# A change to a kernel

A Trainium2 kernel in Tile. Each change is traced through the code before it is run; then its result is given, and at the end why.

## The inputs

From the reference program:

~~~python
D_MODEL = 1024
BATCH = 1
SEQ = 512
DEPTH = 1
SSD_EXPAND = 2
D_INNER = SSD_EXPAND * D_MODEL
SSD_HEAD_DIM = 64
SSD_HEADS = D_INNER // SSD_HEAD_DIM
SSD_GROUPS = 8
D_STATE = 128
SSD_CONV = 4
SSD_CHUNK = 128
SSD_CONV_DIM = D_INNER + 2 * SSD_GROUPS * D_STATE
SSD_NORM_GROUP = D_INNER // SSD_GROUPS
ATTN_WINDOWS = (128, 512, 2048)
ATTN_DILATIONS = (1, 4, 16)
ATTN_N_GROUPS = 3
ATTN_HEADS_PER_GROUP = 8
ATTN_HEAD_DIM = 64
ATTN_BLOCK = 128
ATTN_WIDTH = ATTN_N_GROUPS * ATTN_HEADS_PER_GROUP * ATTN_HEAD_DIM
ATTN_OUT = ATTN_HEADS_PER_GROUP * ATTN_HEAD_DIM
D_FF = 2816
FFN_CONV = 3
EPS = 1e-6
IN_WIDTHS = (D_INNER, SSD_CONV_DIM, SSD_HEADS, ATTN_WIDTH, ATTN_WIDTH, ATTN_WIDTH, D_MODEL, D_MODEL)
IN_SPLITS = tuple(sum(IN_WIDTHS[:i + 1]) for i in range(len(IN_WIDTHS) - 1))
D_IN_PROJ = sum(IN_WIDTHS)
kernel_name = 'hybrid_ssd_dilated_attn_block'
_drawn_inputs = setup_inputs
def setup_inputs(seed: int = 0) -> dict:
    key = jax.random.key(seed)
    ks = jax.random.split(key, 20)
    f32 = jnp.float32
    def dense(k, shape, fan_in):
        return jax.random.normal(k, shape, f32) * fan_in ** -0.5
    def gain(k, shape):
        return 1.0 + 0.05 * jax.random.normal(k, shape, f32)
    x = jax.random.normal(ks[0], (BATCH, SEQ, D_MODEL), f32)
    norm1_g = gain(ks[1], (DEPTH, D_MODEL))
    w_in = dense(ks[2], (DEPTH, D_MODEL, D_IN_PROJ), D_MODEL)
    ssd_conv_w = dense(ks[3], (DEPTH, SSD_CONV, SSD_CONV_DIM), SSD_CONV)
    ssd_conv_b = 0.02 * jax.random.normal(ks[4], (DEPTH, SSD_CONV_DIM), f32)
    dt0 = jnp.exp(jax.random.uniform(ks[5], (DEPTH, SSD_HEADS), f32, math.log(1e-3), math.log(1e-1)))
    dt_bias = dt0 + jnp.log(-jnp.expm1(-dt0))
    a_log = jnp.log(jax.random.uniform(ks[6], (DEPTH, SSD_HEADS), f32, 1.0, 16.0))
    d_skip = 1.0 + 0.1 * jax.random.normal(ks[7], (DEPTH, SSD_HEADS), f32)
    ssd_norm_g = gain(ks[8], (DEPTH, D_INNER))
    w_ssd_proj = dense(ks[9], (DEPTH, D_INNER, D_MODEL), D_INNER)
    q_norm_g = gain(ks[10], (DEPTH, ATTN_HEAD_DIM))
    k_norm_g = gain(ks[11], (DEPTH, ATTN_HEAD_DIM))
    w_attn_proj = dense(ks[12], (DEPTH, ATTN_OUT, D_MODEL), ATTN_OUT)
    w_out = dense(ks[13], (DEPTH, D_MODEL, D_MODEL), D_MODEL)
    norm2_g = gain(ks[14], (DEPTH, D_MODEL))
    w_up = dense(ks[15], (DEPTH, D_MODEL, 2 * D_FF), D_MODEL)
    ffn_conv_w = dense(ks[16], (DEPTH, FFN_CONV, 2 * D_FF), FFN_CONV)
    ffn_conv_b = 0.02 * jax.random.normal(ks[17], (DEPTH, 2 * D_FF), f32)
    w_down = dense(ks[18], (DEPTH, D_FF, D_MODEL), D_FF)
    return {'x': x, 'norm1_g': norm1_g, 'w_in': w_in, 'ssd_conv_w': ssd_conv_w, 'ssd_conv_b': ssd_conv_b,
            'dt_bias': dt_bias, 'a_log': a_log, 'd_skip': d_skip, 'ssd_norm_g': ssd_norm_g,
            'w_ssd_proj': w_ssd_proj, 'q_norm_g': q_norm_g, 'k_norm_g': k_norm_g,
            'w_attn_proj': w_attn_proj, 'w_out': w_out, 'norm2_g': norm2_g, 'w_up': w_up,
            'ffn_conv_w': ffn_conv_w, 'ffn_conv_b': ffn_conv_b, 'w_down': w_down}
def setup_inputs(seed=0):
    import zlib
    import numpy as np
    out = dict(_drawn_inputs(seed))
    spreads = {}
    factors = {'ssd_conv_b': 3.782, 'q_norm_g': 8.0, 'k_norm_g': 8.0, 'ffn_conv_b': 4.343}
    for name, (base, spread) in spreads.items():
        noise = np.random.default_rng([zlib.crc32(name.encode()), seed]).standard_normal(out[name].shape)
        drawn = base * np.exp(spread * noise) if base else spread * noise
        out[name] = __import__('jax').numpy.asarray(drawn.astype(out[name].dtype))
    for name, factor in factors.items():
        out[name] = (out[name] * factor).astype(out[name].dtype)
    return out
~~~

## The kernel

This version passes the check below. Parts that the changes do not touch are left out, as marked.

~~~python
from contextlib import ExitStack
import concourse.bass as bass
import concourse.tile as tile
from concourse import mybir
from concourse.masks import make_identity
from concourse._compat import with_exitstack
F32 = mybir.dt.float32
F32R = mybir.dt.float32r
AF = mybir.ActivationFunctionType
ALU = mybir.AluOpType
AX = mybir.AxisListType
PSUM = bass.MemoryType.PSUM
DRAM = bass.MemoryType.DRAM
P = 128
S = 512
NT = S // P
D = 1024
KD = D // P
EPS = 1e-6
NEG = -1.0e30
# ... lines 21 to 28 stand in the diff
NF = DFF // P
@with_exitstack
def kernel_body(
    ctx: ExitStack,
    tc: tile.TileContext,
    x, norm1_g, w_in, ssd_conv_w, ssd_conv_b, dt_bias, a_log, d_skip, ssd_norm_g,
    w_ssd_proj, q_norm_g, k_norm_g, w_attn_proj, w_out, norm2_g, w_up,
    ffn_conv_w, ffn_conv_b, w_down, out,
):
    nc = tc.nc
    x, out = x[0], out[0]
    w_in, w_ssd_proj, w_attn_proj, w_out, w_up, w_down = (
        w[0] for w in (w_in, w_ssd_proj, w_attn_proj, w_out, w_up, w_down))
    def stt(o, a, s, b, op0, op1):
        nc.vector.scalar_tensor_tensor(o, a, s, b, op0=op0, op1=op1)
    def pool(name, side="left", bufs=1):
        return tc.tile_pool(name=name, bufs=bufs, side=side, reuse_waits="tile")
    cp = ctx.enter_context(pool("const"))
    wp = ctx.enter_context(pool("weights"))
    pp = ctx.enter_context(tc.tile_pool(name="psum", bufs=1, space=PSUM))
    dp = ctx.enter_context(tc.tile_pool(name="dram", bufs=1, space=DRAM))
    def bank(tag, name):
        return pp.tile([P, 512], F32, tag=tag, name=name, bufs={"mm": 4, "tr": 2, "aux": 2}[tag])
    def chan_piece(w, c0, n, k0=0, nk=KD):
        return w[k0 * P:(k0 + nk) * P, c0:c0 + n].rearrange("(k p) c -> p k c", p=P)
    pieces = []
    def v_pieces(g):
        return [chan_piece(w_in, V0 + g * 512, 512, k, 2) for k in range(0, KD, 2)]
    pieces += v_pieces(0)
    pieces += [chan_piece(w_in, c0 + g * 512 + j * P, P) for g in range(3) for c0 in (Q0, K0) for j in range(4)]
    pieces += v_pieces(1) + v_pieces(2)
    for g in range(8):
        pieces += [chan_piece(w_in, c, P) for c in (
            B0 + g * P, C0 + g * P, XS0 + g * 256, XS0 + g * 256 + P, Z0 + g * 256, Z0 + g * 256 + P)]
    pieces += [chan_piece(w_in, c0 + m * P, P) for c0 in (GS0, GA0) for m in range(KD)]
    pieces += [chan_piece(w_attn_proj, m * 256, 256, 0, 4) for m in range(4)]
    pieces += [chan_piece(w_ssd_proj, m * 512, 512, k, 2) for m in range(2) for k in range(0, 16, 2)]
    pieces += [chan_piece(w_out, n * 512, 512, k, 2) for n in range(2) for k in range(0, KD, 2)]
    first_up = len(pieces)
    pieces += [chan_piece(w_up, i * DFF + m * P, P) for m in range(NF) for i in range(2)]
    pieces += [chan_piece(w_down, n * 512, 512, k, 2) for k, n in
               ((0, 1), (2, 1), (4, 1), (0, 0), (2, 0), (14, 0), (4, 0), (16, 0), (18, 0), (20, 0))]
    raws, made = [], []
    used = [0]
    marks = {}
    def load_piece():
        n = len(raws)
        raw = wp.tile([P, pieces[n].shape[1], pieces[n].shape[2]], F32, tag="raw", name=f"raw{n}", bufs=3)
        nc.sync.dma_start(raw, pieces[n])
        raws.append(raw)
    def make_piece():
        n = len(made)
        if n == len(pieces):
            return
        if n == len(raws):
            load_piece()
        raw, shape = raws[n], list(raws[n].shape)
        hi = wp.tile(shape, F32R, tag="whi", name=f"whi{n}", bufs=3)
        lo = wp.tile(shape, F32R, tag="wlo", name=f"wlo{n}", bufs=3)
        nc.scalar.copy(hi, raw)
        marks["lo"] = nc.vector.tensor_sub(lo, raw, hi.bitcast(F32))
        made.append((hi, lo))
    def prefetch(n=2):
        while len(made) < min(used[0] + n, len(pieces)):
            make_piece()
    def next_piece(ahead=1):
        i = used[0]
        used[0] += 1
        while len(made) < min(i + 1 + ahead, len(pieces)):
            make_piece()
        return made[i]
    sides = []
    def tick():
        for s in list(sides):
# ... lines 103 to 105 left out
            try:
                s[1] = (next(s[0]) or 1) - 1
            except StopIteration:
                sides.remove(s)
    def start(gen, wait=0):
        sides.append([gen, wait])
    def finish():
        while sides:
            tick()
    def mm_chan(ps, w, xh, xl, c=0, n=P, nk=KD, t0=0, nt=S, ticks=True, lo_first=False):
# ... lines 116 to 125 left out
    ctx.enter_context(tc.manual_schedule(engines={mybir.EngineType.PE}))
    ident = cp.tile([P, P], F32, tag="ident", name="ident")
    make_identity(nc, ident)
# ... lines 129 to 136 left out
    triu = cp.tile([P, P], F32, tag="triu", name="triu")
    nc.gpsimd.affine_select(out=triu, in_=ones, pattern=[[1, P]], compare_op=ALU.is_ge,
# ... lines 139 to 153 left out
    acs = cp.tile([P, NT, 32], F32, tag="acs", name="acs")
    dtt = cp.tile([P, NT, 32], F32, tag="dtt", name="dtt")
    dtd = cp.tile([P, NT, 32], F32, tag="dtd", name="dtd")
    cdec = cp.tile([P, NT, 32], F32, tag="cdec", name="cdec")
# ... lines 158 to 167 left out
    comb = comb_cm.__enter__()
    hT_cm = pool("hT")
    hT = hT_cm.__enter__()
# ... lines 171 to 175 left out
    yp = yp_cm.__enter__()
    ysb = yp.tile([P, 16, S], F32, tag="ysb", name="ysb")
    def wide(b):
        return ysb[:, b:b + 2, :].rearrange("p a b -> p (a b)")
    def rstd(ss, rs, n):
        nc.vector.tensor_scalar(ss, ss, 1.0 / n, EPS, op0=ALU.mult, op1=ALU.add)
        return nc.gpsimd.tensor_tensor(rs, ss, nhalf.broadcast_to(tuple(ss.shape)) if ss.shape[1] > 1 else nhalf, op=ALU.pow)
    def transpose_half(hn, t, half, name, oh, ol):
        ps = bank("tr", f"tr_{name}{t}_{half}")
        for k in range(4):
            kk = half * 4 + k
            nc.tensor.transpose(ps[:, k * P:(k + 1) * P], hn[:, kk * P:(kk + 1) * P], ident)
        p3 = ps.rearrange("p (k t) -> p k t", k=4)
        o = (slice(None), slice(half * 4, half * 4 + 4), slice(t * P, (t + 1) * P))
        nc.scalar.copy(oh[o], p3)
        return lambda: nc.vector.tensor_sub(ol[o], p3, oh[o].bitcast(F32))
    gbr = ysb[0:1, 14:16, :].rearrange("p a b -> p (a b)")
    nc.sync.dma_start(gbr, norm1_g)
    for t in range(NT):
# ... lines 195 to 197 left out
    def warm(n, name):
        ps = bank("tr", f"ps_warm{name}")
# ... lines 200 to 202 left out
    def gain(i):
        ps = bank("aux", f"ps_gb{i}")
        nc.tensor.matmul(ps, ones[0:1, :], gbr[:, i * 512:(i + 1) * 512], start=True, stop=True)
        gb1.append(ps)
# ... lines 207 to 216 left out
    def first_scale(t, half):
        c = slice(half * 512, (half + 1) * 512)
# ... lines 219 to 224 left out
    def params():
        r1, r2, r3, r4 = (ysb[:n, 12, i * P:(i + 1) * P] for i, n in enumerate((128, 111, 88, 44)))
        dskr = ysb[:, 13, 0:32]
# ... lines 228 to 239 left out
        yield 4
        ps = bank("tr", "ps_sc")
        o = 0
        for r, n in ((r1, 128), (r2, 111), (r3, 88), (r4, 44)):
            nc.tensor.transpose(ps[:, o:o + n], r, ident[:n, :n])
            o += n
        nc.vector.tensor_copy(sc[:, :371], ps[:, :371])
        with tc.issue_after(marks["pow"].ins):
# ... lines 248 to 250 left out
            for i in range(2):
                c = slice(i * 64, (i + 1) * 64)
                nc.gpsimd.tensor_copy(dsk[c, :], dskr[c].rearrange("p (b i) -> p i b", i=2)[:, i, :])
    def time_steps():
        def small(i):
            return ysb[:, 13, i * P:(i + 1) * P] if i < 4 else ysb[:, 15, (i - 4) * P:(i - 3) * P]
        wdt = ysb[:, 14, 0:256].rearrange("p (k c) -> p k c", k=KD)
# ... lines 258 to 260 left out
        yield 8
# ... lines 262 to 266 left out
        yield 1
        ps = bank("aux", "ps_dt")
# ... lines 269 to 272 left out
        dtr = ysb[0:64, 12, :]
        nc.scalar.activation(dtr, ps[:64, :], AF.Identity, bias=dtb, scale=1.0)
        yield 2
        ps = bank("aux", "ps_dtT")
        for c in range(NT):
            nc.tensor.transpose(ps[:, c * 64:(c + 1) * 64], dtr[:, c * P:(c + 1) * P], ident[:64, :64])
        v, e, r, s_, s2, h = (small(i) for i in range(6))
        dt4 = ps[:, :256].rearrange("p (c i h) -> p i c h", c=NT, i=2)
        v3 = v.rearrange("p (c h) -> p c h", c=NT)
# ... lines 282 to 285 left out
        yield 1
# ... lines 287 to 291 left out
        yield 1
# ... lines 293 to 295 left out
        yield 1
        nc.vector.tensor_scalar(v, v, 0.0, None, op0=ALU.max)
        dt2 = dtt.rearrange("p c h -> p (c h)")
        stt(dt2, h, 2.0, v, ALU.mult, ALU.add)
        av = small(6)
        stt(av.rearrange("p (c h) -> p c h", c=NT), dtt, -1.0, abc.unsqueeze(1).broadcast_to((P, NT, 32)),
            ALU.mult, ALU.mult)
        yield 5
        ps = bank("aux", "ps_acs")
        nc.tensor.matmul(ps[:, 0:P], triu, av, start=True, stop=True)
# ... lines 306 to 313 left out
        nc.vector.tensor_mul(dtd.rearrange("p c h -> p (c h)"), dt2, dd)
        nc.scalar.activation(ea, acs2, AF.Exp)
        yield 2
        ps = bank("aux", "ps_acsT")
        nc.tensor.transpose(ps[:, 0:P], acs2, ident)
        nc.tensor.transpose(ps[:, P:2 * P], ea, ident)
        at = ysb[:, 14, 256:512].rearrange("p (j l) -> p j l", j=2)
        nc.vector.tensor_copy(at, ps[:, :2 * P].rearrange("p (j l) -> p j l", j=2))
        for j, scr in enumerate((scr_a, scr_e)):
            for c in range(NT):
                nc.sync.dma_start(scr[:, c * P:(c + 1) * P], at[c * 32:(c + 1) * 32, j, :])
# ... lines 325 to 327 left out
    aa = aa_cm.__enter__()
    ab_cm = pool("attn_b", side="right")
    ab = ab_cm.__enter__()
    mneg = aa.tile([P, 5, P], F32, tag="mneg", name="mneg")
    def masks():
        for j in range(4):
            nc.vector.tensor_scalar(mneg[:, j, :], (triu, tril)[j % 2], -NEG, NEG, op0=ALU.mult, op1=ALU.add)
        res4 = aa.tile([P, 4], F32, tag="res4", name="res4")
        nc.vector.reduce_sum(res4, ident.rearrange("p (a b) -> p b a", b=4), axis=AX.X)
        nc.vector.tensor_mul(mneg[:, 4, :].rearrange("p (a b) -> p a b", b=4),
                             tril.rearrange("p (a b) -> p a b", b=4),
                             res4.unsqueeze(1).broadcast_to((P, 32, 4)))
        nc.vector.tensor_scalar(mneg[:, 4, :], mneg[:, 4, :], -NEG, NEG, op0=ALU.mult, op1=ALU.add)
        yield 1
    start(masks(), 3)
    kts = [(aa, ab)[i].tile([P, 4, S], F32, tag=f"kt{i}", name=f"kt{i}") for i in range(2)]
    vts = [(aa, ab)[i].tile([P, NT, 512], F32, tag=f"vt{i}", name=f"vt{i}") for i in range(2)]
    qts = [(aa, ab)[i].tile([P, 4, S], F32, tag=f"qt{i}", name=f"qt{i}") for i in range(2)] + [ysb[:, 0:4, :]]
    sts = [comb.tile([P, NT, 2, 8], F32, tag=f"st{g}", name=f"st{g}") for g in range(3)]
# ... lines 347 to 350 left out
    def proj_tok(g, name, fin, first=False):
        pss = [bank("mm", f"ps_{name}{b}") for b in range(NT)]
# ... lines 353 to 358 left out
        if first:
            used[0] = 2
            with tc.manual_schedule(engines={mybir.EngineType.DVE, mybir.EngineType.Activation}):
# ... lines 362 to 408 left out
        for kq in range(3 if first else 0, 4):
            w = next_piece()
            for b in range(NT):
# ... lines 412 to 418 left out
    def proj_chan(g, which):
        nm = f"{which}_{g}"
        dest = kts[g % 2] if which else qts[g]
        sq = []
        for j in range(4):
            w = next_piece()
            ps = bank("mm", f"ps_qk{nm}_{j}")
            mm_chan(ps, w, hh, hl)
            o = dest[:, j, :]
            if g == 0:
                nc.scalar.copy(o, ps)
            else:
                nc.scalar.copy(o.rearrange("p (q i) -> p q i", q=4), ps.rearrange("p (i q) -> p q i", q=4))
            tick()
            sq.append(ab.tile([P, S], F32, tag="qsq", name=f"qsq{nm}_{j}", bufs=4))
            nc.scalar.activation(sq[j], o, AF.Square)
        start(norm_heads(which, g, dest, sq), 1)
    def norm_heads(which, g, dest, sq):
        nm = f"{which}_{g}"
        scr = scr_q[2 * g + which]
        ps = bank("aux", f"ps_hs{nm}")
        for j in range(4):
            nc.tensor.matmul(ps[j * 32:(j + 1) * 32, :], heads, sq[j], start=True, stop=True)
        hs = ab.tile([P, S], F32, tag="hs", name=f"hs{nm}", bufs=1)
        nc.scalar.activation(hs, ps, AF.Identity, bias=epsb, scale=1.0 / 64)
        for j in range(4):
            nc.gpsimd.dma_start(scr[0, 2 * j:2 * j + 2, :], hs[j * 32:j * 32 + 2, :])
        rv = ab.tile([P, 32], F32, tag="hrv", name=f"hrv{nm}", bufs=1)
        nc.gpsimd.dma_start(rv, scr[0].rearrange("h (p c) -> (h p) c", c=32))
        nc.gpsimd.tensor_tensor(rv, rv, nhalf.broadcast_to((P, 32)), op=ALU.pow)
# ... lines 449 to 453 left out
        yield 12
        for i in range(2):
# ... lines 456 to 458 left out
            if i == 0:
                yield 1
    pv = {}
    def chain(g, j, b, nb):
        nm = f"{g}_{j}_{b}"
        qt, kt, vt, st = qts[g], kts[g % 2], vts[g % 2], sts[g]
        blocks, w = [], 0
        for q in range(b, b + nb):
            nk = 2 if (g == 0 and q > 0) else 1
            blocks.append((q, nk, w))
            w += nk * P
        pss = [bank(tag, f"ps_s{nm}_{h}") for h, tag in enumerate(("mm", "mm") if g == 0 else ("aux", "tr"))]
        for q, nk, o in blocks:
            for h in range(2):
                hp = slice(h * 64, (h + 1) * 64)
# ... lines 474 to 476 left out
        for h in range(2):
            s = aa.tile([P, 512], F32, tag="s", name=f"s{nm}_{h}", bufs=6)
            ss.append(s)
# ... lines 480 to 482 left out
            else:
                nc.vector.tensor_add(s.rearrange("p (r k) -> p r k", k=P), pss[h].rearrange("p (r k) -> p r k", k=P),
                                     mneg[:, (1, 4)[g - 1]].unsqueeze(1).broadcast_to((P, nb, P)))
            if blocks[0][1] == blocks[-1][1]:
                nc.vector.reduce_max(st[:, b:b + nb, 0, 2 * j + h],
                                     s.rearrange("p (r k) -> p r k", r=nb), axis=AX.X, negate=True)
            else:
                for q, nk, o in blocks:
                    nc.vector.reduce_max(st[:, q, 0, 2 * j + h:2 * j + h + 1], s[:, o:o + nk * P], axis=AX.X, negate=True)
            for q, nk, o in blocks:
                nc.scalar.activation(s[:, o:o + nk * P], s[:, o:o + nk * P], AF.Exp,
                                     bias=st[:, q, 0, 2 * j + h:2 * j + h + 1],
                                     accum_out=st[:, q, 1, 2 * j + h:2 * j + h + 1])
        pts = []
        for h in range(2):
            if g == 0:
                if h == 0:
                    yield 4
            else:
                yield LAG if h == 0 else 1
            pst = bank("tr", f"ps_pt{nm}_{h}")
            for o in range(0, w, P):
                nc.tensor.transpose(pst[:, o:o + P], ss[h][:, o:o + P], ident)
            pt = aa.tile([P, 512], F32, tag="pt", name=f"pt{nm}_{h}", bufs=4)
            nc.scalar.copy(pt[:, :w], pst[:, :w])
            pts.append(pt)
        yield PVLAG
        if b == 0:
            pv[g, j] = bank("aux", f"ps_pv{g}_{j}")
        pso = pv[g, j]
        for q, nk, o in blocks:
            for h in range(2):
                for kb in range(nk):
                    nc.tensor.matmul(pso[h * 64:(h + 1) * 64, q * P:(q + 1) * P],
                                     vt[:, q - nk + 1 + kb, (2 * j + h) * 64:(2 * j + h + 1) * 64],
                                     pts[h][:, o + kb * P:o + (kb + 1) * P], start=(kb == 0), stop=(kb == nk - 1))
        if b + nb == NT:
            o = ysb[:, 4 + 4 * g + j, :]
            if g == 0:
                nc.vector.tensor_copy(o, pso)
            else:
                nc.vector.tensor_copy(o.rearrange("p (i q) -> p q i", q=4), pso.rearrange("p (q i) -> p q i", q=4))
            if j == 3:
                for c in range(NT):
                    dst = (stat[c * P:(c + 1) * P, g, :] if g == 0 else
                           stat.rearrange("(i q) g s -> q i g s", q=4)[c, :, g, :])
                    nc.sync.dma_start(dst, st[:, c].rearrange("p a h -> p (a h)"))
                if g == 2:
                    start(combine(), COMB)
    def launch(g):
        nb = 2 if g == 0 else 4
        for j in range(4):
            for b in range(0, NT, nb):
                start(chain(g, j, b, nb))
                yield 2
    def combine():
        st = comb.tile([P, NT, 3, 2, 8], F32, tag="cst", name="cst")
        nc.sync.dma_start(st, stat.rearrange("(t p) g (a h) -> p t g a h", p=P, a=2))
        yield 1
        mx = comb.tile([P, NT, 8], F32, tag="mx", name="mx")
        nc.vector.tensor_tensor(mx, st[:, :, 0, 0, :], st[:, :, 1, 0, :], op=ALU.min)
        nc.vector.tensor_tensor(mx, mx, st[:, :, 2, 0, :], op=ALU.min)
        f = comb.tile([P, NT, 3, 8], F32, tag="f", name="f")
        for g in range(3):
            nc.vector.tensor_sub(f[:, :, g, :], mx, st[:, :, g, 0, :])
        nc.scalar.activation(f, f, AF.Exp)
        den = comb.tile([P, NT, 8], F32, tag="den", name="den")
        tmp = comb.tile([P, NT, 3, 8], F32, tag="tmp", name="tmp")
        for g in range(3):
            nc.vector.tensor_mul(tmp[:, :, g, :], f[:, :, g, :], st[:, :, g, 1, :])
        nc.vector.tensor_add(den, tmp[:, :, 0, :], tmp[:, :, 1, :])
        nc.vector.tensor_add(den, den, tmp[:, :, 2, :])
        nc.vector.reciprocal(den, den)
# ... lines 556 to 562 stand in the diff
        nc.vector.tensor_copy(ft, ps[:24, :])
        nc.sync.dma_start(scr_f, ft)
        yield 2
        fbs = {}
        def load(j, g):
            fbs[j, g] = comb.tile([P, S], F32, tag="fb", name=f"fb{j}_{g}", bufs=3)
            for i in range(2):
                r = g * 8 + 2 * j + i
                nc.sync.dma_start(fbs[j, g][i * 64:(i + 1) * 64, :], scr_f[r, :].partition_broadcast(64))
        for g in range(3):
            load(0, g)
        yield 2
        for j in range(4):
            acc = ysb[:, 4 + j, :]
            for g in range(3):
                num = ysb[:, 4 + 4 * g + j, :]
                nc.vector.tensor_mul(num, num, fbs[j, g])
                if g > 0:
                    nc.vector.tensor_add(acc, acc, num)
                if j < 3:
# ... lines 583 to 589 stand in the diff
        def keep_v(b, ps):
            marks["v"] = nc.scalar.copy(vts[g % 2][:, b, :], ps)
        proj_tok(g, f"v{g}_", keep_v, g == 0)
    proj_v(0)
    for g in range(3):
        for which in (0, 1):
            proj_chan(g, which)
        if g == 0:
            start(launch(0), LAUNCH[0])
    for g in (1, 2):
# ... lines 600 to 613 stand in the diff
            hs = slice(4 * g, 4 * g + 4)
            bc = late["b"].tile([P, 4, S], F32, tag="bc", name=f"bc_{g}", bufs=2)
            nc.sync.dma_start(bc, scr_a[hs, :].partition_broadcast(P))
            eb = late["b"].tile([P, 2, S], F32, tag="eb", name=f"eb_{g}", bufs=2)
            for i in range(2):
                nc.sync.dma_start(eb[i * 64:(i + 1) * 64],
                                  scr_e[hs, :].rearrange("(b i) l -> i b l", i=2)[i].partition_broadcast(64))
            decay[g] = bc, eb
    def ssd_side(g, bct, xst, zs, at):
# ... lines 623 to 673 stand in the diff
                nc.vector.tensor_copy(prev[:, 0], p3)
            else:
# ... lines 676 to 717 stand in the diff
            banks.append(bank("mm", f"ps_ssd{g}_{i}"))
            mm_chan(banks[i], w, hh, hl)
            if (g, i) == (0, 1):
                ab_cm.__exit__(None, None, None)
                late["a"] = sa_cm.__enter__()
                branch_tiles(0)
            if (g, i) != (0, 0):
# ... lines 725 to 737 stand in the diff
                aa_cm.__exit__(None, None, None)
                ap = ap_cm.__enter__()
                for k in "hl":
                    merged[k] = ap.tile([P, 4, S], F32R, tag="a" + k, name="a" + k)
                sb_cm = pool("ssd_b", side="right")
# ... lines 743 to 757 stand in the diff
        gate(m, early[m // 2][:, m % 2, :])
    finish()
    sb_cm.__exit__(None, None, None)
    gp_cm = pool("gates", side="right")
    gp = gp_cm.__enter__()
    gt = gp.tile([P, 16, S], F32, tag="gt", name="gt")
    for i in range(3):
        nc.gpsimd.tensor_copy(gt[:, 2 * i:2 * i + 2, :], early[i])
    sa_cm.__exit__(None, None, None)
    sqs, rrs = {}, {}
    nl_cm = pool("late")
    nl = nl_cm.__enter__()
    def squares(n):
        for g in range(4 * n, 4 * n + 4):
            sqs[g] = nl.tile([P, 2, S], F32, tag="sq", name=f"sqn{g}", bufs=4)
            nc.scalar.activation(sqs[g], ysb[:, 2 * g:2 * g + 2, :], AF.Square)
            nc.gpsimd.tensor_add(sqs[g][:, 0, :], sqs[g][:, 0, :], sqs[g][:, 1, :])
    def norm_sums(n):
        ps = bank("aux", f"ps_n{n}")
        for i in range(4):
            nc.tensor.matmul(ps[i * 32:(i + 1) * 32, :], ones[:, 0:32], sqs[4 * n + i][:, 0, :], start=True, stop=True)
        vv = nl.tile([P, S], F32, tag="vv", name=f"vv{n}", bufs=2)
        nc.scalar.activation(vv, ps, AF.Identity, bias=epsb, scale=1.0 / 256)
        for i in range(4):
            nc.gpsimd.dma_start(scr_v[4 * n + i:4 * n + i + 1, :], vv[i * 32:i * 32 + 1, :])
        rv = nl.tile([P, 16], F32, tag="rv", name=f"rv{n}", bufs=2)
        nc.gpsimd.dma_start(rv, scr_v[4 * n:4 * n + 4].rearrange("h (p c) -> (h p) c", c=16))
        nc.gpsimd.tensor_tensor(rv, rv, nhalf.broadcast_to((P, 16)), op=ALU.pow)
        nc.gpsimd.dma_start(scr_r[4 * n:4 * n + 4].rearrange("h (p c) -> (h p) c", c=16), rv)
        for g in range(4 * n, 4 * n + 4):
            rrs[g] = nl.tile([P, S], F32, tag="rr", name=f"rr{g}", bufs=8)
            nc.gpsimd.dma_start(rrs[g], scr_r[g].partition_broadcast(P))
    def normed(g):
        with tc.issue_after(marks["lo"].ins):
            for b in (2 * g, 2 * g + 1):
                stt(ysb[:, b, :], ysb[:, b, :], sc[:, GS + b:GS + b + 1], rrs[g], ALU.mult, ALU.mult)
    for m in range(6, 16):
        if m in (6, 8):
            squares((m - 6) // 2)
        gate(m, gt[:, m, :])
        if m in (7, 9):
            norm_sums((m - 7) // 2)
# ... lines 800 to 805 stand in the diff
            m = 2 * m2 + j
            ps = bank("mm", f"ps_ap{m}")
            mm_chan(ps, w, merged["h"], merged["l"], c=j * P, nk=4)
# ... lines 809 to 814 stand in the diff
    mp = mp_cm.__enter__()
    mh = mp.tile([P, KD, S], F32R, tag="mh", name="mh")
    ml = mp.tile([P, KD, S], F32R, tag="ml", name="ml")
    with pool("ysplit") as sp:
        splits = {}
        def split_y(n):
            if n not in splits and n < 16:
                splits[n] = []
                for k in range(2):
                    b = (n % 8) * 2 + k
                    yh = sp.tile([P, S], F32R, tag="yh", name=f"yh{n}_{k}", bufs=6)
                    yl = sp.tile([P, S], F32R, tag="yl", name=f"yl{n}_{k}", bufs=6)
                    nc.scalar.copy(yh, ysb[:, b, :])
                    nc.vector.tensor_sub(yl, ysb[:, b, :], yh.bitcast(F32))
                    splits[n].append((yh, yl))
            return splits.get(n)
        for m4 in range(2):
            pss = [bank("mm", f"ps_sp{m4}_{j}") for j in range(4)]
            for k2 in range(8):
                hi, lo = next_piece()
                ys = split_y(8 * m4 + k2)
                split_y(8 * m4 + k2 + 1)
                for j in range(4):
                    if j == 2:
                        prefetch()
                    cs = slice(j * P, (j + 1) * P)
                    for i, (w, xi) in enumerate(((hi, 0), (hi, 1), (lo, 0))):
                        for k in range(2):
                            nc.tensor.matmul(pss[j], w[:, k, cs], ys[k][xi],
                                             start=(k2 == 0 and i == 0 and k == 0),
                                             stop=(k2 == 7 and i == 2 and k == 1))
            for j in range(4):
                m = m4 * 4 + j
                nc.vector.tensor_mul(gt[:, m, :], gt[:, m, :], pss[j])
                nc.vector.tensor_add(gt[:, m, :], gt[:, m, :], gt[:, 8 + m, :])
                nc.scalar.copy(mh[:, m, :], gt[:, m, :])
                nc.vector.tensor_sub(ml[:, m, :], gt[:, m, :], mh[:, m, :].bitcast(F32))
    gp_cm.__exit__(None, None, None)
    ap_cm.__exit__(None, None, None)
    yp_cm.__exit__(None, None, None)
    act_cm = pool("act", side="right")
    actp = act_cm.__enter__()
    act = actp.tile([P, NF, S], F32, tag="act", name="act")
    h2_cm = pool("h2", side="right")
    h2p = h2_cm.__enter__()
    h2h = h2p.tile([P, KD, S], F32R, tag="h2h", name="h2h")
    h2l = h2p.tile([P, KD, S], F32R, tag="h2l", name="h2l")
    x1_cm = pool("x1", side="right")
    n2 = x1_cm.__enter__()
    x1 = n2.tile([P, NT, D], F32, tag="x1", name="x1")
    x1d = dp.tile([S, D], F32, tag="x1d", name="x1d")
    nc.sync.dma_start(x1, x.rearrange("(t p) d -> p t d", p=P))
    def mm_tok(xs, nk, name, fin, last, ahead=lambda k: None):
        pss = [bank("mm", f"ps_{name}{b}") for b in range(NT)]
        def part(b, k0, w):
            for j, (ww, i) in enumerate(((w[0], 0), (w[0], 1), (w[1], 0))):
                for k in range(2):
                    nc.tensor.matmul(pss[b], xs(k0 + k, i)[:, b * P:(b + 1) * P], ww[:, k, :],
                                     start=(k0 == 0 and j == 0 and k == 0),
                                     stop=(k0 == nk - 2 and j == 2 and k == 1))
        for k0 in range(0, nk - 2 * last, 2):
            w = next_piece()
            for b in range(NT):
                part(b, k0, w)
                if b == 1:
                    ahead(k0 + 2)
                    prefetch()
        ws = [next_piece(0) for i in range(last)]
        for i in range(1, last):
            ahead(nk - 2 * last + 2 * i)
        def ending(b):
            for i, w in enumerate(ws):
                part(b, nk - 2 * last + 2 * i, w)
# ... lines 888 to 891 left out
        for b in range(NT):
# ... lines 893 to 895 left out
    sums = n2.tile([P, NT, 2], F32, tag="sums", name="sums")
    def add_x1(nh, b, ps):
        cs = slice(nh * 512, (nh + 1) * 512)
        nc.vector.tensor_add(x1[:, b, cs], x1[:, b, cs], ps)
        junk = n2.tile([P, 512], F32, tag="junk", name=f"junk{nh}_{b}", bufs=2)
        nc.scalar.activation(junk, x1[:, b, cs], AF.Square, accum_out=sums[:, b, nh:nh + 1])
# ... lines 902 to 910 left out
    def second_scale(b, half):
        c = slice(half * 512, (half + 1) * 512)
        stt(hn2[b][:, c], x1[:, b, c], rs2[b], gb2[:, c], ALU.mult, ALU.mult)
    tr2 = {}
    def second_t(b, tag="tr"):
        for half in range(2):
            ps = bank(tag, f"tr_h{b}_{half}")
            for k in range(4):
                kk = half * 4 + k
                nc.tensor.transpose(ps[:, k * P:(k + 1) * P], hn2[b][:, kk * P:(kk + 1) * P], ident)
            tr2[b, half] = p3 = ps.rearrange("p (k t) -> p k t", k=4)
            o = (slice(None), slice(half * 4, half * 4 + 4), slice(b * P, (b + 1) * P))
            nc.scalar.copy(h2h[o], p3)
    def second_l(b):
        for half in range(2):
            o = (slice(None), slice(half * 4, half * 4 + 4), slice(b * P, (b + 1) * P))
# ... lines 927 to 931 left out
    def quad(kh, th):
        return (slice(None), slice(4 * kh, 4 * kh + 4), slice(th * H, (th + 1) * H))
# ... lines 934 to 936 left out
    def f_copy(b):
        for half, f in enumerate(((f11, f12), (f21, f22))[b // 2]):
            nc.scalar.copy(f[:, :, b % 2 * P:(b % 2 + 1) * P], tr2[b, half])
    W = {}
    raw_tag = [0]
    def load_up(m):
        if 2 <= m < NF:
            W[m] = {}
            for i in range(2):
# ... lines 946 to 948 left out
                t = wp.tile(list(src.shape), F32, tag="whi" if own else "raw", name=f"rawup{m}_{i}", bufs=3)
                nc.sync.dma_start(t, src)
                W[m]["gu"[i]] = t
    def lo_half(k):
        return (slice(None), slice(4 * k, 4 * k + 4), slice(None))
# ... lines 954 to 973 left out
    def cast(m, x):
# ... lines 975 to 978 left out
        hi = p.tile(list(src.shape), F32R, tag=tag + "hi", name=f"uhi{x}_{m}", bufs=n)
        lo = p.tile(list(src.shape), F32R, tag=tag + "lo", name=f"ulo{x}_{m}", bufs=n)
        nc.scalar.copy(hi, src)
# ... lines 982 to 1001 left out
    def sum_1(m):
        if fast(m):
            tsum[m] = gu.tile([P, 3, H], F32, tag="ts", name=f"ts{m}", bufs=1)
            nc.scalar.copy(tsum[m][:, 0], ba[m]["a"][:, :H])
# ... lines 1006 to 1010 left out
    def sum_u(m):
        if fast(m):
            ua[m] = gu.tile([P, S], F32, tag="ua", name=f"ua{m}", bufs=1)
            nc.vector.tensor_add(ua[m].rearrange("p (a t) -> p a t", a=2), tsum[m][:, 1:3],
                                 ba[m]["b"][:, H:].unsqueeze(1).broadcast_to((P, 2, H)))
# ... lines 1016 to 1044 left out
    up_cm = tc.manual_schedule(engines={mybir.EngineType.DVE, mybir.EngineType.Activation, mybir.EngineType.Pool})
    up_cm.__enter__()
# ... lines 1047 to 1054 left out
    ps = ending(2)
# ... lines 1056 to 1062 left out
    ps = ending(3)
    mp_cm.__exit__(None, None, None)
    pre_cm = pool("pre")
    pre = pre_cm.__enter__()
    ss_cm = pool("sums")
    ssp = ss_cm.__enter__()
# ... lines 1069 to 1076 left out
    up0 = [bank("mm", f"ps_u0_{i}") for i in range(2)]
# ... lines 1078 to 1082 left out
    wu.append(next_piece(0))
# ... lines 1084 to 1086 left out
    second_t(3, "aux")
    second_l(3)
    x1_cm.__exit__(None, None, None)
    wx_cm = pool("wx")
    wx = wx_cm.__enter__()
    wx.tile([P, 80], F32, tag="pad", name="wxpad")
    gu_cm = pool("gu")
    gu = gu_cm.__enter__()
    for i in range(2):
        mm_chan(up0[i], wu[i], h2h, h2l, t0=256, nt=256, ticks=False, lo_first=True)
    def split_s(i, src):
        nc.scalar.copy(sh[:, i], src)
# ... lines 1099 to 1104 left out
    up1 = [bank("mm", f"ps_u1_{i}") for i in range(2)]
# ... lines 1106 to 1130 left out
    def split_act(k, p, tag, bufs):
        t = p.tile([P, 2, S], F32R, tag=tag, name=f"{tag}{len(asp)}_{k}", bufs=bufs)
        nc.scalar.copy(t[:, 0, :], act[:, k, :])
        nc.vector.tensor_sub(t[:, 1, :], act[:, k, :], t[:, 0, :].bitcast(F32))
        return t
    for m in range(2, NF):
# ... lines 1137 to 1140 left out
        if fast(m):
            ba[m] = {k: bank(t, f"ps_u{k}{m}") for k, t in (("a", "mm"), ("b", "mm"), ("c", "aux"), ("d", "tr"))}
            steps = [(lambda p=p: product(m, *p)) for p in PRODUCTS]
        else:
            pss = [bank(t, f"ps_u{m}_{i}") for i, t in enumerate(("aux", "tr"))]
# ... lines 1146 to 1219 left out
    h2_cm.__exit__(None, None, None)
    dn_cm = pool("down", side="right")
    dn = dn_cm.__enter__()
# ... lines 1223 to 1234 left out
    gu_cm.__exit__(None, None, None)
    wx_cm.__exit__(None, None, None)
    ss_cm.__exit__(None, None, None)
    chain_cm = pool("chain")
    chp = chain_cm.__enter__()
    xb_cm = pool("x1b", side="right")
    x1b = xb_cm.__enter__().tile([P, NT, D], F32, tag="x1b", name="x1b")
# ... lines 1242 to 1246 left out
    sums = [[chp.tile([P, 2, 512], F32, tag=f"c{j}{i}", name=f"c{j}_{i}") for i in range(4)] for j in range(2)]
# ... lines 1248 to 1258 left out
    def form_s(x):
        k, i = x.split("_")
# ... lines 1261 to 1271 left out
    def prepare(x):
        k, i = x.split("_")
# ... lines 1274 to 1284 left out
        if k in NEEDS and f"{NEEDS[k]}_{i}" not in formed:
            form_s(f"{NEEDS[k]}_{i}")
# ... lines 1287 to 1291 left out
        else:
            j, more = CHAIN[k]
            hi = wp.tile([P, 2, 512], F32R, tag="whi", name=f"dhi{x}", bufs=3)
            lo = wp.tile([P, 2, 512], F32R, tag="wlo", name=f"dlo{x}", bufs=3)
            nc.scalar.copy(hi, sums[j][i])
# ... lines 1297 to 1302 left out
        nc.scalar.copy(t[:, 0], src)
        nc.vector.tensor_sub(t[:, 1], src, t[:, 0].bitcast(F32))
        ready[x] = w, t
    def add(ps, b, n, sign=1, last=False):
# ... lines 1307 to 1313 left out
    TAGS = {"A": ("mm", 4), "B": ("mm", 4), "a": ("aux", 2), "b": ("aux", 2), "c": ("tr", 2)}
    banks, begun = {}, set()
    def products(x, only=None):
        k = x.split("_")[0]
        bs = SETS[k]
        if bs not in banks:
            banks[bs] = [bank(TAGS[bs][0], f"ps_d{bs}{b}") for b in range(TAGS[bs][1])]
        pss = banks[bs]
        if k in "AB":
            w = ready[x]
            i = int(x.split("_")[1])
# ... lines 1325 to 1330 left out
        for b, ps, xs in todo:
# ... lines 1332 to 1340 left out
    def adds(*l):
        def run():
            for bs, b, blk, n, sign, last in l:
                add(banks[bs][b], blk, n, sign, last)
# ... lines 1345 to 1368 left out
    for n, x in enumerate(ORDER):
        if n + 2 < len(ORDER):
            prepare(ORDER[n + 2])
        if x == "P2_2":
            for b in range(2):
                products("P2_2", b)
                products("P2_3", b)
                add(banks["B"][b], b, 0, 1, 1)
# ... lines 1377 to 1380 left out
    up_cm.__exit__(None, None, None)
    xb_cm.__exit__(None, None, None)
    chain_cm.__exit__(None, None, None)
    dn_cm.__exit__(None, None, None)
    pre_cm.__exit__(None, None, None)
    act_cm.__exit__(None, None, None)
# ... lines 1387 to 1390 left out
def kernel(**inputs):
# ... lines 1392 to 1398 left out
    for name in _INS:
        a = _np.ascontiguousarray(inputs[name])
        arrays[f"in_{name}_dram"] = a
        args.append(nc.dram_tensor(f"in_{name}_dram", a.shape, _mybir.dt.from_np(a.dtype), kind="ExternalInput").ap())
    for i, (shape, dtype) in enumerate(_OUTS):
        dt = _mybir.dt.from_np(_np.dtype(dtype))
        args.append(nc.dram_tensor(f"out_{i}_dram", shape, dt, kind="ExternalOutput").ap())
# ... lines 1406 to 1409 left out
~~~

## The check

Each version is built for the chip and then run in the instruction-level simulator with its race detector on. The run must end, and the outputs must be finite and agree with the reference within bounds. A version can fail by a data race, a semaphore race, a deadlock, NaN or inf, wrong values, a read of memory that it has not written, or a refusal by the build. The simulator fills memory that was never written with NaN and refuses most reads of bytes that still belong to an earlier tile. Tile gives a tile its slot at its first write; tiles of one tag take their slots in the order in which the code first writes them, while other ready work may be reordered; a deadlock over slots is found when the kernel is built.

## Change 1, to the kernel above

~~~diff
--- before.py
+++ after.py
@@ -21,8 +21,9 @@
 LAG, PVLAG = 2, 2
 LAUNCH = (14, 5, 13)
 COMB = 11
-G0, G1, GN = (2, 1, 1, 1), (5, 2, 4, 2), (7, 2, 2)
-G2W, YL = 4, 3
+GROUP = (9, 11, 12, 13, 14, 15, 17, 18, 19, 21, 22, 23)
+FIRST = (12, 14, 15, 16, 17, 18, 19, 20, 21, 23, 24, 25)
+SILU = (8, 10, 14)
 Z0, XS0, B0, C0, DT0 = 0, 2048, 4096, 5120, 6144
 Q0, K0, V0, GS0, GA0 = 6176, 7712, 9248, 10784, 11808
 DFF = 2816
@@ -556,7 +557,7 @@
         for g in range(3):
             nc.vector.tensor_mul(f[:, :, g, :], f[:, :, g, :], den)
         yield 2
-        ps = bank("tr", "ps_fT")
+        ps = bank("mm", "ps_fT")
         for t in range(NT):
             nc.tensor.transpose(ps[:24, t * P:(t + 1) * P], f[:, t].rearrange("p g h -> p (g h)"), ident)
         ft = comb.tile([24, S], F32, tag="ft", name="ft")
@@ -583,7 +584,7 @@
                     load(j + 1, g)
             ah, al = merged["h"], merged["l"]
             nc.scalar.copy(ah[:, j, :], acc)
-            yield 1
+            yield 3
             nc.vector.tensor_sub(al[:, j, :], acc, ah[:, j, :].bitcast(F32))
             yield 1
     def proj_v(g):
@@ -600,14 +601,20 @@
         start(launch(g), LAUNCH[g])
     for g in (1, 2):
         proj_v(g)
+    ssd_cm = tc.manual_schedule(engines={mybir.EngineType.DVE, mybir.EngineType.Activation})
+    ssd_cm.__enter__()
     sa_cm = pool("ssd_a")
     late = {}
     def conv4(ps, blk, acc):
+        yield 1
         nc.scalar.activation(acc, ps, AF.Identity, bias=sc[:, CB + blk:CB + blk + 1],
                              scale=sc[:, CW + 96 + blk:CW + 97 + blk])
         for sh in (1, 2, 3):
             i = CW + (3 - sh) * 32 + blk
             stt(acc[:, sh:], ps[:, :S - sh], sc[:, i:i + 1], acc[:, sh:], ALU.mult, ALU.add)
+    def keep_z(ps, o):
+        yield 1
+        nc.scalar.copy(o, ps)
     decay = {}
     def load_decay(g):
         if g < 8:
@@ -623,51 +630,58 @@
         sp = late["b"]
         def T(tag, shape, bufs=1):
             return sp.tile(shape, F32, tag=tag, name=f"{tag}_{g}", bufs=bufs)
+        waits = iter([b - a for a, b in zip(at, at[1:])])
         hs = slice(4 * g, 4 * g + 4)
         mt, eb = decay[g]
         m4 = mt.rearrange("p h (c l) -> p h c l", c=NT)
         nc.vector.tensor_sub(m4, acs[:, :, hs].rearrange("p c h -> p h c").unsqueeze(3).broadcast_to((P, 4, NT, P)), m4)
-        yield 1
+        yield next(waits)
         nc.scalar.activation(mt, mt, AF.Relu)
+        yield next(waits)
         nc.scalar.activation(mt, mt, AF.Exp, scale=-1.0)
-        yield at["cb"]
-        cbm = T("cbm", [P, NT, P])
-        ps = bank("aux", f"ps_cb{g}")
-        for c in range(NT):
-            cs = slice(c * P, (c + 1) * P)
-            nc.tensor.matmul(ps[:, cs], bct[:, 0, cs], bct[:, 1, cs], start=True, stop=True)
-        nc.vector.tensor_mul(cbm, ps.rearrange("p (c l) -> p c l", c=NT),
-                             triu.unsqueeze(1).broadcast_to((P, NT, P)))
+        yield next(waits)
         btok = T("btok", [P, 3, P])
-        ps = bank("tr", f"ps_bt{g}")
+        psb = bank("tr", f"ps_bt{g}")
         for c in range(3):
-            nc.tensor.transpose(ps[:, c * P:(c + 1) * P], bct[:, 0, c * P:(c + 1) * P], ident)
-        nc.scalar.copy(btok.rearrange("p c n -> p (c n)"), ps[:, :3 * P])
-        yield 1
-        nc.vector.tensor_mul(m4, m4, cbm.unsqueeze(1).broadcast_to((P, 4, NT, P)))
-        yield at["x"]
-        xdt = T("xdt", [P, NT, 4, 64])
-        xdc = T("xdc", [P, 3, 4, 64])
+            nc.tensor.transpose(psb[:, c * P:(c + 1) * P], bct[:, 0, c * P:(c + 1) * P], ident)
+        p4s = []
         for hf in range(2):
-            ps = bank("tr", f"ps_xt{g}_{hf}")
+            ps = bank(("tr", "aux")[hf], f"ps_xt{g}_{hf}")
             for c in range(2):
                 for j in range(2):
                     o = c * 256 + j * P
                     t0 = (2 * hf + c) * P
                     nc.tensor.transpose(ps[:, o:o + P], xst[:, j, t0:t0 + P], ident)
-            p4 = ps.rearrange("p (c h d) -> p c h d", c=2, h=4)
-            cc = slice(2 * hf, 2 * hf + 2)
-            nc.vector.tensor_mul(xdt[:, cc], p4, dtt[:, cc, hs].unsqueeze(3).broadcast_to((P, 2, 4, 64)))
+            p4s.append(ps.rearrange("p (c h d) -> p c h d", c=2, h=4))
+        psc = bank("aux", f"ps_cb{g}")
+        for c in range(NT):
+            cs = slice(c * P, (c + 1) * P)
+            nc.tensor.matmul(psc[:, cs], bct[:, 0, cs], bct[:, 1, cs], start=True, stop=True)
+        yield next(waits)
+        nc.scalar.copy(btok.rearrange("p c n -> p (c n)"), psb[:, :3 * P])
+        xdt = T("xdt", [P, NT, 4, 64])
+        xdc = T("xdc", [P, 3, 4, 64])
+        for hf in range(2):
             n = 2 - hf
             cc = slice(2 * hf, 2 * hf + n)
-            nc.vector.tensor_mul(xdc[:, cc], p4[:, :n], dtd[:, cc, hs].unsqueeze(3).broadcast_to((P, n, 4, 64)))
-            yield 1
+            nc.vector.tensor_mul(xdc[:, cc], p4s[hf][:, :n], dtd[:, cc, hs].unsqueeze(3).broadcast_to((P, n, 4, 64)))
+        cbm = T("cbm", [P, NT, P])
+        nc.vector.tensor_mul(cbm, psc.rearrange("p (c l) -> p c l", c=NT),
+                             triu.unsqueeze(1).broadcast_to((P, NT, P)))
+        yield next(waits)
+        for hf in range(2):
+            cc = slice(2 * hf, 2 * hf + 2)
+            nc.vector.tensor_mul(xdt[:, cc], p4s[hf], dtt[:, cc, hs].unsqueeze(3).broadcast_to((P, 2, 4, 64)))
+        yield next(waits)
         prev = T("prev", [P, 3, 4, 64])
         pst = [bank("aux", f"ps_st{g}_{i}") for i in range(2)]
         sts = [pst[c // 2][:, c % 2 * 256:c % 2 * 256 + 256] for c in range(3)]
         for c in range(3):
             nc.tensor.matmul(sts[c], btok[:, c, :], xdc[:, c].rearrange("p h d -> p (h d)"),
                              start=True, stop=True)
+        yield next(waits)
+        nc.vector.tensor_mul(m4, m4, cbm.unsqueeze(1).broadcast_to((P, 4, NT, P)))
+        yield next(waits)
         for c in range(3):
             p3 = sts[c].rearrange("p (h d) -> p h d", h=4)
             if c == 0:
@@ -676,42 +690,45 @@
                 nc.vector.tensor_mul(prev[:, c], prev[:, c - 1],
                                      cdec[:, c, hs].unsqueeze(2).broadcast_to((P, 4, 64)))
                 nc.vector.tensor_add(prev[:, c], prev[:, c], p3)
-        yield at["y"]
-        sq = T("sq", [P, 2, S])
+        yield next(waits)
+        outs = []
         for j in range(2):
-            b = 2 * g + j
-            y = ysb[:, b, :]
-            psy = bank("aux", f"ps_y{g}_{j}")
+            psy = bank(("aux", "tr")[j], f"ps_y{g}_{j}")
             for c in range(NT):
                 cs = slice(c * P, (c + 1) * P)
                 for i in range(2):
                     nc.tensor.matmul(psy[i * 64:(i + 1) * 64, cs], xdt[:, c, 2 * j + i, :],
                                      mt[:, 2 * j + i, cs], start=True, stop=True)
-            pso = bank("aux", f"ps_o{g}_{j}")
+            pso = bank(("aux", "tr")[j], f"ps_o{g}_{j}")
             for c in range(1, NT):
                 cs = slice(c * P, (c + 1) * P)
                 nc.tensor.matmul(pso[:, cs], prev[:, c - 1, 2 * j:2 * j + 2, :].rearrange("p h d -> p (h d)"),
                                  bct[:, 1, cs], start=True, stop=True)
+            outs.append((psy, pso))
+        sq = T("sq", [P, S])
+        for j in range(2):
+            yield next(waits)
+            if j == 0:
+                load_decay(g + 2)
+            b = 2 * g + j
+            y = ysb[:, b, :]
+            psy, pso = outs[j]
             stt(y, xst[:, j, :], dsk[:, b:b + 1], psy, ALU.mult, ALU.add)
-            nc.vector.tensor_mul(sq[:, j, P:], pso[:, P:], eb[:, j, P:])
-            nc.vector.tensor_add(y[:, P:], y[:, P:], sq[:, j, P:])
+            nc.vector.tensor_mul(sq[:, P:], pso[:, P:], eb[:, j, P:])
+            nc.vector.tensor_add(y[:, P:], y[:, P:], sq[:, P:])
             nc.vector.tensor_mul(y, y, zs[:, j, :])
-            yield YL - j
-        load_decay(g + 2)
     def silus(*tiles):
         for o in tiles:
             nc.scalar.activation(o, o, AF.Silu)
         yield 1
-    normal = dict(zip(("cb", "x", "y"), GN))
     tiles = {}
     def branch_tiles(g):
         tiles[g] = [late["a"].tile([P, 2, S], F32, tag=t, name=f"{t}_{g}", bufs=2) for t in ("bct", "xst", "zs")]
         return tiles[g]
     for g in range(8):
-        if g > 1:
+        if g > 0:
             branch_tiles(g)
-        if g > 1:
-            start(ssd_side(g, *tiles[g], normal), G2W if g == 2 else 0)
+            start(ssd_side(g, *tiles[g], GROUP), GROUP[0])
         banks = []
         for i in range(6):
             w = next_piece()
@@ -725,13 +742,13 @@
                 bct, xst, zs = tiles[g]
                 for k in ((0, 1) if (g, i) == (0, 1) else (i,)):
                     if k < 2:
-                        conv4(banks[k], 16 + 8 * k + g, bct[:, k, :])
+                        start(conv4(banks[k], 16 + 8 * k + g, bct[:, k, :]))
                     elif k < 4:
-                        conv4(banks[k], 2 * g + k - 2, xst[:, k - 2, :])
+                        start(conv4(banks[k], 2 * g + k - 2, xst[:, k - 2, :]))
                     else:
-                        nc.scalar.copy(zs[:, k - 4, :], banks[k])
-            if i % 2 and g > 0:
-                start(silus(tiles[g][i // 2]), 1)
+                        start(keep_z(banks[k], zs[:, k - 4, :]))
+            if i % 2:
+                start(silus(tiles[g][i // 2]), SILU[i // 2] - 2 * i - 1)
             tick()
             if (g, i) == (0, 4):
                 assert not any(s[0].__name__ in ("chain", "launch") for s in sides)
@@ -743,15 +760,15 @@
                 late["b"] = sb_cm.__enter__()
                 load_decay(0)
                 load_decay(1)
-                start(ssd_side(0, *tiles[0], dict(zip(("cb", "x", "y"), G0))), G0[3])
-            if (g, i) == (0, 5):
-                start(ssd_side(1, *branch_tiles(1), dict(zip(("cb", "x", "y"), G1))), G1[3])
-                start(silus(*tiles[0]), 1)
+                start(ssd_side(0, *tiles[0], FIRST), FIRST[0] - 10)
+    def sigmoid(ps, o):
+        yield 1
+        nc.scalar.activation(o, ps, AF.Sigmoid)
     def gate(m, o):
         w = next_piece()
         ps = bank("mm", f"ps_gate{m}")
         mm_chan(ps, w, hh, hl)
-        nc.scalar.activation(o, ps, AF.Sigmoid)
+        start(sigmoid(ps, o))
         tick()
     early = [late["a"].tile([P, 2, S], F32, tag=t, name=f"{t}_gate", bufs=2) for t in ("bct", "xst", "zs")]
     for m in range(6):
@@ -800,6 +817,7 @@
         if m in (14, 15):
             normed(2 * (m - 14))
             normed(2 * (m - 14) + 1)
+    finish()
     for m2 in range(4):
         w = next_piece()
         for j in range(2):
@@ -809,6 +827,7 @@
             nc.vector.tensor_mul(gt[:, 8 + m, :], gt[:, 8 + m, :], ps)
         normed(4 + m2)
     nl_cm.__exit__(None, None, None)
+    ssd_cm.__exit__(None, None, None)
     hT_cm.__exit__(None, None, None)
     comb_cm.__exit__(None, None, None)
     mp_cm = pool("merged")
~~~

### Trace

1. The diff, hunk by hunk.
- Constants: `GROUP` and `FIRST` (12 entries each) and `SILU` replace `G0`, `G1`, `GN`, `G2W`, `YL`.
- `combine`: `ps_fT` moves from tag `tr` to `mm`, and `yield 1` becomes `yield 3` before the `al` subtraction.
- `ssd_cm`: DVE and Activation keep code order from before the SSD loop until after `nl_cm` exits.
- `conv4` becomes a generator and `keep_z` is new; both yield before they read an `mm` bank.
- `ssd_side`: re-cut into steps. Tags `aux` and `tr`; tiles `btok`, `xdt`, `xdc`, `cbm`, `prev`; `sq` shrinks to `[P, S]`; `load_decay(g + 2)` moves ahead of the y reads.
- Group loop: `branch_tiles` for g > 0, `start` for conv, copy and silu, and group 0 started at (0, 4).
- `gate`: the sigmoid is deferred. A `finish()` is added before the `m2` loop. `ssd_cm` exits.

2. Does the wait iterator run out? Twelve entries give 11 differences. The uses are after the subtraction, Relu, Exp, PE transposes, `xdc`/`cbm`, `xdt`, state matmuls, the `m4` multiply and `prev` (9), then one for each j (2). That makes 11, so no `StopIteration` comes early.

3. Tick clock. `SILU[i // 2] - 2 * i - 1` and `FIRST[0] - 10` imply two ticks per piece, one of them inside `mm_chan`, whose body and the head of `tick` are left out. By `s[1] = (next(s[0]) or 1) - 1`, `yield n` resumes n ticks later. On that reading group g starts at 12g+10, and every step runs at 12g + `GROUP` entry + 1. Group 0 starts at 13.

4. Does silu follow its conv? For i=1 the conv is started with 3 ticks done, enters at 4 and does its work at 5; the silu runs at 9. For i=3: 9 against 11. For i=5: `keep_z` at 13, silu at 15. The silu start waits 5, 3 and 3 put it at least four ticks after `start`, against two for the conv. PE first reads `bct` and `xst` at 14 (group 0: 17), after silus at 9 and 11. `zs` is read at 23 (group 0: 25), after 15. Each read follows its writer in code, so Tile sees the dependency.

5. `aux` and `tr` slots, two each. A middle group, offsets from 12g: at 14 `ps_bt` and `ps_xt_0` take `tr`, and `ps_xt_1` and `ps_cb` take `aux`. At 15 `btok` frees `ps_bt` and `cbm` frees `ps_cb`; at 16 the `xdt` multiplies free both xt banks. At 18 two state banks take `aux`, freed at 20. At 22 `psy`/`pso` for j=0 take `aux` and for j=1 take `tr`, freed at 23 and 24. The next group's transposes come at 26. Group 0 has them at 17, frees its last bank at 26, and group 1 transposes at 12+14=26. Is that a clash? Group 0 stands earlier in `sides`, so its reads are coded first, and they depend on nothing from group 1. The bank waits have no cycle.

6. `ps_fT` in `mm`. From piece (0, 1) on, a conv bank written during piece i is read by work emitted before piece i+1 is over. So at most the current bank, one pending bank and `ps_fT` are live, three of four. `nc.vector.tensor_copy(ft, ps[:24, :])` follows the transposes at once. Leaving `tr` also keeps it clear of group 0's j=1 banks at 24 to 26.

7. `combine` is longer. It reads `ysb` blocks 4 to 15, and group 2 writes blocks 4 and 5. The assertion at (0, 4) puts the last chain at tick 10 or earlier. With `COMB` = 11, `combine` begins by 22; +1, +2, +2, +2 gives j=0 by 29, and each j takes 4 ticks. Block 4 is last read by 32, block 5 by 36, block 7 by 44. Group 2 writes block 4 at 24+23=47 and group 3 writes block 6 at 59. Even so late, the old values are used first. The time at which `merged` is first needed has not moved.

8. Branch tiles, two buffers. Group g reuses group g-2's slots. The last reads of `xst` and `zs` come at 12(g-2)+24=12g, and the first write, to `bct`, at 12g+3. For group 2: group 0 ends at 26, the write is at 27. `early` reuses group 6's slots: last read 96, sigmoid later. Tags with one buffer (`btok`, `xdt`, `xdc`, `prev`, `cbm`, `sq`) are next written at 27 or later for group 1, after group 0's last use at 26.

9. `load_decay(g + 2)` at j=0 precedes in code the reads `eb[:, j, P:]` of group g. Does `eb_{g+2}` overwrite live data? Two slots exist, held by g and g+1, and a tile's release depends on all its accessors, so the DMA waits for j=1's multiply. Can that close a cycle? In DVE order the `lo` subtraction of a new piece may stand before j=1's multiply. If its raw DMA were coded after the `eb` DMA, a strict SP order would cycle: `eb` DMA, j=1 multiply, `lo` subtraction, raw DMA. But the manual sets in force here name only PE, DVE and Activation, so SP stays with the scheduler, where the raw DMA is ready work and may pass the one without a slot. This closes on that freedom. The `bc` DMA is safe: `mt` was last read by the psy matmuls, coded earlier. `decay[g+2]` exists by 12g+23 (group 0: 25), needed at 12g+34.

10. In-order DVE and Activation with weights. Making piece i+1, or i+2 by prefetch, evicts piece i-2 or i-1 of the three `whi`/`wlo` slots, whose matmuls are already coded. Chains still running: `s` has 6 buffers with about four live, `pt` has 4 with at most three live. The transposes and PV matmuls that free them are coded before the reuse.

11. Gates. Each sigmoid is emitted on the next piece's first tick, so two `mm` banks are live. The first `finish()` stands before `nc.gpsimd.tensor_copy(gt[:, 2 * i:2 * i + 2, :], early[i])`, and the new one before the multiply of `gt[:, 8 + m, :]`. `squares(1)` at m=8 reuses `sq` slots read by `norm_sums(0)` at m=7. `normed` waits on `rrs` DMAs coded earlier, and its edge points back to an older `lo`.

12. Operands. `xdc`, `xdt`, `cbm` and the `pso` product each take one PSUM input and one SBUF input, within the Trainium skill's PSUM limit of one PSUM tensor input per VectorE instruction. All matmuls into shared banks are single `start=True` writes on disjoint regions, so no cleared bit loses a sum. The slice `pso[:, P:]` reads only written columns. `sq` shrinks, so space falls.

13. Weighing. No step found a certain fault. The riskiest access is the early `eb` load; it is closed by the release on all accessors and by SP being absent from `engines={mybir.EngineType.DVE, mybir.EngineType.Activation}`. Were that wrong, a slot deadlock would come first. The forecast is a pass.

Verdict before the run: it passes the check (chance of passing: 82 in 100).

### Result

The version passed the check. It also gave the right result on a Trainium2 chip.

## Why change 1 passed

A near version deadlocked:

~~~text
DeadlockException: Deadlock detected!
Tile eb_2_2959 (needed by I-2960, InstDMACopy from kernel.py::626) is waiting for a slot of tag 'eb' of pool 'ssd_b' (bufs=2); all of that tag's slots are held by eb_0_2582, eb_1_2587.
Tile bc_3_3254 (needed by I-3255, InstDMACopy from kernel.py::623) is waiting for a slot of tag 'bc' of pool 'ssd_b' (bufs=2); all of that tag's slots are held by bc_1_2585, bc_2_2957.
Tile ps_fT_2949 (needed by I-2950, InstMatmult from kernel.py::562) is waiting for a slot of tag 'tr' of pool 'psum' (bufs=2); all of that tag's slots are held by ps_o0_1_2921, ps_y0_1_2912.
[cut]
~~~

From that version to this one:

~~~diff
--- before.py
+++ after.py
@@ -558,5 +558,5 @@
             nc.vector.tensor_mul(f[:, :, g, :], f[:, :, g, :], den)
         yield 2
-        ps = bank("tr", "ps_fT")
+        ps = bank("mm", "ps_fT")
         for t in range(NT):
             nc.tensor.transpose(ps[:24, t * P:(t + 1) * P], f[:, t].rearrange("p g h -> p (g h)"), ident)
~~~

The riskiest place is `combine`'s `ps_fT` at tick 25, on the trace's reading of the left-out tick lines. Group 0's matmuls took both `tr` slots at 24 through `bank(("aux", "tr")[j], ...)`; their readers come at 26, for j=1. `combine` comes at 25, so its transposes and `nc.vector.tensor_copy(ft, ps[:24, :])` are coded in between.

The near version asked for a `tr` slot there. Its message names the pair: `ps_fT_2949` waits while `ps_o0_1_2921` and `ps_y0_1_2912` hold the tag. DVE keeps code order under `ssd_cm`, so the copy of `ps_fT` precedes the j=1 reads that would free those banks. Copy waits for transposes, transposes for a slot, slot for reads behind the copy. The `eb_2` and `bc_3` waits are likely consequences, since only the tag differs between the versions.

`ps = bank("mm", "ps_fT")` breaks the cycle. Of four `mm` slots, the current piece and one whose deferred reader is still pending (at tick 25, `keep_z` of group 1's last piece) hold two; `ps_fT` is the third. In the earlier kernel both y banks were `aux` and were read without a yield after their matmuls, and DVE was not held to code order there.

The deciding rule, from the code and the message: where all of a tag's slots are held, any readers that an engine kept in code order has of the tile whose slot is to be freed must be coded before the next user's own reader on the same engine.

The trace in hindsight. Step 6 decided it: it counted three of four `mm` banks and noted that leaving `tr` keeps `ps_fT` clear of group 0's j=1 banks "at 24 to 26". Step 7's tick 22 start gives 22+1+2 = 25 for `ps_fT`, inside that window, though the DVE cycle was not spelled out. Step 13 ranked the early `eb` load as riskiest. The pass shows that this load does not deadlock the build; step 9's reason, free order on SP, stays an argument about the scheduler, not run separately. Steps 3 and 9 rest on the left-out tick lines or on scheduler freedom.

To carry over. When a change holds PSUM banks across a yield and also fixes DVE order, list every other generator that takes the same tag in that window, and check that the readers freeing its slot are coded before that generator's own reader.
